# Transformer layer: SSD and pooling mixer, convolutional gated FFN, gated embedding

A Trainium2 kernel in Tile, and a series of changes to it. Each change is traced through the code, then its result is given.

The kernel runs one layer on 256 tokens of width 2048, with the activations that meet streamed weights split into high and low F32R parts so that three matmul products per block stand in for one F32 product. `token_major` and `feature_major` stream weight blocks through `raw`, `whi` and `wlo` tiles and accumulate into 512-column `main` tiles in PSUM, while the `work` list places side jobs of the SSD and pooling branches between weight blocks. Large SBUF tiles share 13 slots of tag `pg`, and transposes (the warm-up aside) and small products share two `misc` PSUM tiles. Waits come from tracked reads and writes of tiles in code order, and a tile whose tag has no free slot waits until an earlier tile's last reader is done. `tc.issue_after` adds issue-order edges only, for loads not marked `ahead`, the first weight splits and some side work.

## The inputs

The reference program's inputs, by name, type and shape:

~~~text
x: float32 [1, 256, 2048]
p: float32 [1, 1, 256, 256]
mix_norm_pre: float32 [1, 2048]
mix_norm_post: float32 [1, 2048]
w_in: float32 [1, 2048, 3616]
ssd_conv_w: float32 [1, 5, 1536]
ssd_conv_b: float32 [1, 1536]
ssd_dt_bias: float32 [1, 2, 16]
ssd_a_log: float32 [1, 2, 16]
ssd_d: float32 [1, 16]
ssd_norm: float32 [1, 1024]
pool_w: float32 [1, 4, 256, 256]
pool_scale: float32 [1, 1024]
w_out: float32 [1, 2048, 2048]
ffn_norm_pre: float32 [1, 2048]
ffn_norm_post: float32 [1, 2048]
w_ffn_up: float32 [1, 2048, 11264]
ffn_conv_w: float32 [1, 3, 5632]
ffn_conv_b: float32 [1, 5632]
w_ffn_down: float32 [1, 5632, 2048]
ple_norm_pre: float32 [1, 2048]
w_ple_gate: float32 [1, 2048, 2048]
w_ple: float32 [1, 256, 2048]
ple_norm_post: float32 [1, 2048]
~~~

## The kernel

This version passes the check below.

~~~python
from contextlib import ExitStack, nullcontext
import numpy as np
import concourse.bacc as bacc
import concourse.bass as bass
import concourse.tile as tile
from concourse import mybir
from concourse.bass_utils import run_bass_kernel_spmd
from concourse.masks import make_identity
F32 = mybir.dt.float32
F32R = mybir.dt.float32r
AF = mybir.ActivationFunctionType
ALU = mybir.AluOpType
P = 128
L = 256
D = 2048
NK = D // P
DSSD = 1024
H = 16
DFF = 5632
NF = DFF // P
DPLE = 256
WINDOWS = (2, 4, 8, 16)
EPS = 1e-6
NAMES = [
    "x", "p", "mix_norm_pre", "mix_norm_post", "w_in", "ssd_conv_w", "ssd_conv_b", "ssd_dt_bias",
    "ssd_a_log", "ssd_d", "ssd_norm", "pool_w", "pool_scale", "w_out", "ffn_norm_pre",
    "ffn_norm_post", "w_ffn_up", "ffn_conv_w", "ffn_conv_b", "w_ffn_down", "ple_norm_pre",
    "w_ple_gate", "w_ple", "ple_norm_post",
]
V_MIX, V_SCW, V_SCB, V_SN, V_PS, V_FN = 0, 16, 76, 88, 96, 104
V_FCW, V_PN, V_FCB, V_N = 120, 252, 268, 312
def pool_matrix():
    m = np.zeros((len(WINDOWS), L, L), np.float32)
    for gi, k in enumerate(WINDOWS):
        for t in range(L):
            lo, hi = max(t - k // 2, 0), min(t + (k - k // 2), L)
            m[gi, lo:hi, t] = np.float32(1.0) / np.float32(hi - lo)
            m[gi, t, t] -= 1.0
    return m
def build(nc, a, out):
    x, p = a["x"][0], a["p"][0, 0]
    w_in, w_out, w_up = a["w_in"][0], a["w_out"][0], a["w_ffn_up"][0]
    w_down, w_gate, w_ple = a["w_ffn_down"][0], a["w_ple_gate"][0], a["w_ple"][0]
    out = out[0]
    def rows(ap):
        return ap.rearrange("(n p) -> n p", p=P)
    with tile.TileContext(nc) as tc, \
            tc.tile_pool(name="const", bufs=1) as cp, \
            tc.tile_pool(name="weights", bufs=1) as wp, \
            tc.tile_pool(name="pages", bufs=1) as gp, \
            tc.tile_pool(name="small", bufs=1) as sp, \
            ExitStack() as early, \
            tc.tile_pool(name="pmain", bufs=6, space=bass.MemoryType.PSUM) as pm, \
            tc.tile_pool(name="pmisc", bufs=2, space=bass.MemoryType.PSUM) as pc:
        def ins(r):
            return getattr(r, "ins", r)
        def page(name, dtype=F32):
            return gp.tile([P, 2048], dtype, tag="pg", bufs=13, name=name)
        def mid(name, dtype=F32):
            return gp.tile([P, 1024], dtype, tag="mid", bufs=3, name=name)
        def tiny(name, n=2):
            return sp.tile([P, n], F32, tag="tiny", bufs=40, name=name)
        def main(name):
            return [pm.tile([P, 512], F32, tag="main", name=f"{name}_{i}") for i in range(2)]
        def misc(name):
            return pc.tile([P, 512], F32, tag="misc", name=name)
        def mm(o, lhsT, rhs, start, stop):
            nc.tensor.matmul(o, lhsT, rhs, start=start, stop=stop, skip_group_check=True)
        ep = early.enter_context(tc.tile_pool(name="early", bufs=1))
        mhalf = cp.tile([P, 4], F32, name="mhalf")
        nc.gpsimd.memset(mhalf, -0.5)
        ident = cp.tile([P, P], F32, name="ident")
        make_identity(nc, ident)
        nc.scalar.activation(tiny("tables", 1), mhalf[:, 0:1], AF.Exp)
        acc, acc2 = [main(f"dtu{t}") for t in range(2)], main("dtu2")
        warm = acc2[1]
        for i in range(9):
            nc.tensor.transpose(warm[:, :P], ident, ident)
        xt = [page(f"x{t}") for t in range(2)]
        vrow = page("vrow")
        vr = vrow[:, :4 * P].rearrange("p (c f) -> p c f", c=4)
        def vload(eng, ch, r0, src, n):
            eng.dma_start(vr[r0:r0 + n, ch, :], src)
        vload(nc.scalar, 0, 0, rows(a["mix_norm_pre"][0]), 16)
        last = {}
        def load(dst, src, ahead=False):
            with tc.issue_after(last["dma"]) if last and not ahead else nullcontext():
                return ins(nc.sync.dma_start(dst, src))
        def xload(c0, c1):
            for t in range(2):
                last["dma"] = load(xt[t][:, c0:c1], x[t * P:(t + 1) * P, c0:c1])
        xload(0, 256)
        vload(nc.gpsimd, 3, 0, a["ssd_conv_w"][0].rearrange("j (n p) -> (j n) p", p=P), 60)
        vload(nc.gpsimd, 3, 60, rows(a["ssd_conv_b"][0]), 12)
        vload(nc.gpsimd, 3, 72, rows(a["ssd_norm"][0]), 8)
        vload(nc.gpsimd, 3, 80, rows(a["pool_scale"][0]), 8)
        vload(nc.gpsimd, 3, 88, rows(a["ffn_norm_pre"][0]), 16)
        vload(nc.gpsimd, 1, 0, a["ffn_conv_w"][0, 0:2].rearrange("j (n p) -> (j n) p", p=P), 88)
        vload(nc.gpsimd, 2, 0, rows(a["ffn_conv_w"][0, 2]), 44)
        vload(nc.gpsimd, 2, 44, rows(a["ple_norm_pre"][0]), 16)
        vload(nc.gpsimd, 2, 60, rows(a["ffn_conv_b"][0]), 44)
        mask = ep.tile([P, 4, P], F32, name="mask")
        nc.gpsimd.dma_start(mask, a["masks"].rearrange("m p f -> p m f"))
        vt = cp.tile([P, V_N], F32, name="vt")
        dtb = ep.tile([P, 32], F32, name="dtb")
        alog = ep.tile([P, 32], F32, name="alog")
        dsk = ep.tile([P, H], F32, name="dsk")
        nc.gpsimd.dma_start(dtb, a["ssd_dt_bias"][0].rearrange("d h -> (d h)").partition_broadcast(P))
        nc.gpsimd.dma_start(alog, a["ssd_a_log"][0].rearrange("d h -> (d h)").partition_broadcast(P))
        nc.gpsimd.dma_start(dsk, a["ssd_d"][0].partition_broadcast(P))
        def vec(i):
            return vt[:, i:i + 1]
        def vturn(ch, c0, n):
            vps = misc(f"vps{ch}")
            nc.tensor.transpose(vps[:, :n], vr[:n, ch, :], ident[:n, :n])
            nc.vector.tensor_copy(vt[:, c0:c0 + n], vps[:, :n])
        vturn(0, 0, 16)
        def split(name, src, nel):
            hi = wp.tile([P, 1056], F32R, tag="whi", bufs=5, name=f"{name}h")
            lo = wp.tile([P, 1056], F32R, tag="wlo", bufs=5, name=f"{name}l")
            last["act"] = ins(nc.scalar.copy(hi[:, :nel], src))
            last["dve"] = ins(nc.vector.tensor_sub(lo[:, :nel], src, hi[:, :nel].bitcast(F32)))
            return hi, lo
        def raw(name, src, a_, b_):
            r = wp.tile([P, 2048], F32, tag="raw", bufs=3, name=name)
            last["dma"] = load(r[:, :a_ * b_].rearrange("p (a b) -> p a b", a=a_), src, True)
            return r
        class Panel:
            def __init__(self, name, nk=NK):
                self.hi = [page(f"{name}h{i}", F32R) for i in range(0, nk, 8)]
                self.lo = [page(f"{name}l{i}", F32R) for i in range(0, nk, 8)]
            def __call__(self, k):
                s = slice((k % 8) * L, (k % 8 + 1) * L)
                return self.hi[k // 8][:, s], self.lo[k // 8][:, s]
        def put(dst, src, scale):
            hi, lo = dst
            return (ins(nc.scalar.activation(hi, src, AF.Identity, scale=scale)),
                    ins(nc.vector.scalar_tensor_tensor(lo, src, scale, hi.bitcast(F32),
                                                       op0=ALU.mult, op1=ALU.subtract)))
        work = []
        def aside():
            for job in (work.pop(0) if work else ()):
                job()
        def columns(acc):
            c = 0
            for o in acc:
                yield o, c
                c += o.shape[-1]
        def token_major(name, w, c0, ks, get, acc, tail=1):
            group, nu = [], len(ks) // 2
            for u in range(nu):
                k0 = ks[2 * u]
                r = raw(f"{name}r{k0}", w[k0 * P:(k0 + 2) * P, c0:c0 + 1024]
                        .rearrange("(k p) c -> p k c", p=P), 2, 1024)
                for j in range(2):
                    group.append((k0 + j, *split(f"{name}{k0}_{j}", r[:, j * 1024:(j + 1) * 1024], 1024)))
                if nu - tail <= u < nu - 1:
                    continue
                order = [(t, o, g, q) for t in range(2) for o in columns(acc[t]) for g in group for q in range(3)] \
                    if u == nu - 1 else \
                    [(t, o, g, q) for g in group for t in range(2) for q in range(3) for o in columns(acc[t])]
                for t, (o, c), (k, wh, wl), q in order:
                    xh, xl = (v[:, t * P:(t + 1) * P] for v in get(k))
                    xx, ww = ((xh, wh), (xh, wl), (xl, wh))[q]
                    mm(o, xx, ww[:, c:c + o.shape[-1]], k == ks[0] and q == 0, k == ks[-1] and q == 2)
                group = []
                aside()
        def feature_major(name, w, c0, get, acc):
            for u in range(4):
                r = raw(f"{name}r{u}", w[u * 512:(u + 1) * 512, c0:c0 + 512]
                        .rearrange("(k p) c -> p k c", p=P), 4, 512)
                for j in range(2):
                    wh, wl = split(f"{name}{u}_{j}", r[:, j * 1024:(j + 1) * 1024], 1024)
                    for kk in range(2):
                        k = 4 * u + 2 * j + kk
                        xh, xl = get(k)
                        for f in range(4):
                            s = slice(kk * 512 + f * P, kk * 512 + (f + 1) * P)
                            for q, (ww, xx) in enumerate(((wh, xh), (wh, xl), (wl, xh))):
                                mm(acc[f // 2][:, f % 2 * L:(f % 2 + 1) * L], ww[:, s], xx,
                                   k == 0 and q == 0 and f % 2 == 0, k == NK - 1 and q == 2)
                aside()
        def rms(name, parts, scale, n=1):
            base = EPS
            for i, q in enumerate(parts):
                m = tiny(f"{name}m{i}", n)
                nc.gpsimd.tensor_scalar(m, q, scale, base, op0=ALU.mult, op1=ALU.add)
                base = m
            r = tiny(f"{name}r", n)
            nc.gpsimd.tensor_tensor(r, m, mhalf[:, :n], op=ALU.pow)
            return r
        def panel_part(name, pan, src, vcol, k0, k1):
            first = None
            for k in range(k0, k1, 2):
                ps = misc(f"{name}t{k}")
                for j in range(2):
                    for t in range(2):
                        nc.tensor.transpose(ps[:, (2 * j + t) * P:(2 * j + t + 1) * P],
                                            src[t][:, (k + j) * P:(k + j + 1) * P], ident)
                for j in range(2):
                    done = put(pan(k + j), ps[:, j * L:(j + 1) * L], vec(vcol + k + j))
                    first = first or done
            return first
        def row_rstd(name, src):
            r = []
            for t in range(2):
                q = tiny(f"{name}q{t}", 1)
                junk = page(f"{name}j{t}")
                nc.scalar.activation(junk, src[t], AF.Square, accum_out=q)
                r.append(rms(f"{name}{t}", [q], 1.0 / D))
            return r
        def along_tokens(name, r):
            rb = sp.tile([P, L], F32, tag="rb", bufs=1, name=name)
            ps = misc(f"{name}p")
            for t in range(2):
                w = mid(f"{name}w{t}")
                nc.vector.tensor_copy(w[:, :P], r[t][:, 0:1].to_broadcast([P, P]))
                mm(ps[:, t * P:(t + 1) * P], w[:, :P], ident, True, True)
            nc.vector.tensor_copy(rb, ps[:, :L])
            return rb
        def times_rows(name, acc, rb):
            o = mid(name)
            for i in range(2):
                nc.vector.tensor_tensor(o[:, i * 512:(i + 1) * 512].rearrange("p (f t) -> p f t", f=2),
                                        acc[i].rearrange("p (f t) -> p f t", f=2),
                                        rb.unsqueeze(1).to_broadcast([P, 2, L]), op=ALU.mult)
            return o
        def conv(name, acc, taps, wcol, wstep, bcol):
            cv = mid(name)
            half = taps // 2
            for f in range(4):
                o, i = cv[:, f * L:(f + 1) * L], acc[:, f * L:(f + 1) * L]
                nc.scalar.activation(o, i, AF.Identity, bias=vec(bcol + f), scale=vec(wcol + half * wstep + f))
                for j in range(taps):
                    d = j - half
                    if d == 0:
                        continue
                    lo, hi = max(0, -d), L - max(0, d)
                    nc.vector.scalar_tensor_tensor(o[:, lo:hi], i[:, lo + d:hi + d], vec(wcol + j * wstep + f),
                                                   o[:, lo:hi], op0=ALU.mult, op1=ALU.add)
            return cv
        hn = Panel("hn")
        front = panel_part("hn", hn, xt, V_MIX, 0, 2)
        for i in range(9):
            nc.tensor.transpose(warm[:, :P], xt[1][:, 128:256], ident)
        c_dt = DSSD + 1536
        for u in range(0, NK, 2):
            if u % 4 == 0 and u:
                panel_part("hn", hn, xt, V_MIX, u, u + 4)
            r = [wp.tile([P, 2048], F32, tag="raw", bufs=3, name=f"dtur{u}"), page(f"dtur{u + 1}")]
            for j in range(2):
                last["dma"] = load(r[j][:, :1056], w_in[(u + j) * P:(u + j + 1) * P, c_dt:c_dt + 1056])
                if u + j == 0:
                    xload(256, 512)
                    panel_part("hn", hn, xt, V_MIX, 2, 4)
            if u % 4 == 0 and u < 12:
                xload((u + 4) * P, (u + 8) * P)
            for j in range(2):
                k = u + j
                with tc.issue_after(front[0]), tc.issue_after(front[1]):
                    wh, wl = split(f"dtu{k}", r[j][:, :1056], 1056)
                if k == 8:
                    half = last["act"], last["dve"]
                for t in range(2):
                    xh, xl = (v[:, t * P:(t + 1) * P] for v in hn(k))
                    for q, (xx, ww) in enumerate(((xh, wh), (xh, wl), (xl, wh))):
                        for n in range(3):
                            o = acc2[t][:, :352] if n == 2 else acc[t][n][:, :352]
                            mm(o, xx, ww[:, n * 352:(n + 1) * 352], k == 0 and q == 0, k == NK - 1 and q == 2)
        with tc.issue_after(half[0]), tc.issue_after(half[1]):
            rx = row_rstd("rx", xt)
            vturn(3, 16, 104)
            vturn(1, 120, 88)
            vturn(2, 208, 104)
            m_gt, m_lt = (ep.tile([P, P], F32R, name=n) for n in ("m_gt", "m_lt"))
            nc.vector.tensor_copy(m_gt, mask[:, 2, :])
            nc.vector.tensor_copy(m_lt, mask[:, 3, :])
            aneg = ep.tile([P, 32], F32, name="aneg")
            nc.scalar.activation(aneg, alog, AF.Exp)
            nc.gpsimd.tensor_scalar(aneg, aneg, -1.0, None, op0=ALU.mult)
            pt = page("pt")
            nc.gpsimd.dma_start(pt[:, :512].rearrange("p (t c) -> p t c", t=2), p.rearrange("(t p) c -> p t c", p=P))
            pth = cp.tile([P, 2, L], F32R, name="pth")
            ptl = cp.tile([P, 2, L], F32R, name="ptl")
            ps = misc("ptp")
            for k in range(2):
                for t in range(2):
                    nc.tensor.transpose(ps[:, (2 * k + t) * P:(2 * k + t + 1) * P],
                                        pt[:, t * 256 + k * P:t * 256 + (k + 1) * P], ident)
            pflat = ps.rearrange("p (k t) -> p k t", k=2)
            nc.scalar.copy(pth, pflat)
            nc.vector.tensor_sub(ptl, pflat, pth.bitcast(F32))
        pmat = page("pmat")
        load(pmat.rearrange("p (g s t) -> p g s t", g=4, s=2),
             a["pool_matrix"].rearrange("g (s p) t -> p g s t", p=P))
        poolw = page("poolw")
        load(poolw.rearrange("p (g c d) -> p g c d", g=4, c=2),
             a["pool_w"][0].rearrange("g (c p) d -> p g c d", p=P))
        dt = ep.tile([P, 2, 32], F32, name="dt")
        ut = page("u")
        for t in range(2):
            nc.vector.scalar_tensor_tensor(dt[:, t, :], acc[t][0][:, :32], rx[t], dtb, op0=ALU.mult, op1=ALU.add)
            nc.scalar.activation(ut[:, t * 1024:t * 1024 + 320], acc[t][0][:, 32:352], AF.Identity, scale=rx[t])
            nc.vector.tensor_scalar(ut[:, t * 1024 + 320:t * 1024 + 672], acc[t][1][:, :352], rx[t], None,
                                    op0=ALU.mult)
            nc.scalar.activation(ut[:, t * 1024 + 672:(t + 1) * 1024], acc2[t][:, :352], AF.Identity, scale=rx[t])
        rxb = along_tokens("rxb", rx)
        dtf = dt.rearrange("p t h -> p (t h)")
        e1, e2, e3 = (ep.tile([P, 64], F32, name=f"sp{i}") for i in range(3))
        nc.vector.tensor_scalar(e1, dtf, -1.0, None, op0=ALU.mult)
        nc.vector.tensor_tensor(e1, e1, dtf, op=ALU.min)
        nc.scalar.activation(e1, e1, AF.Exp)
        nc.vector.tensor_scalar(e2, e1, 2.0, None, op0=ALU.add)
        nc.vector.reciprocal(e2, e2)
        nc.vector.tensor_mul(e1, e1, e2)
        nc.vector.tensor_mul(e2, e1, e1)
        nc.vector.tensor_scalar(e3, e2, 1.0 / 15.0, None, op0=ALU.mult)
        for c in (13, 11, 9, 7, 5, 3):
            nc.vector.scalar_tensor_tensor(e3, e3, 1.0 / c, e2, op0=ALU.add, op1=ALU.mult)
        nc.vector.scalar_tensor_tensor(e3, e3, 1.0, e1, op0=ALU.add, op1=ALU.mult)
        nc.vector.tensor_scalar(e3, e3, 2.0, None, op0=ALU.mult)
        nc.vector.scalar_tensor_tensor(dtf, dtf, 0.0, e3, op0=ALU.max, op1=ALU.add)
        da = ep.tile([P, 2, 32], F32, name="da")
        dah = ep.tile([P, 2, 32], F32R, name="dah")
        dal = ep.tile([P, 2, 32], F32, name="dal")
        nc.vector.tensor_tensor(da, dt, aneg.unsqueeze(1).to_broadcast([P, 2, 32]), op=ALU.mult)
        nc.vector.tensor_copy(dah, da)
        nc.vector.tensor_sub(dal, da, dah.bitcast(F32))
        dec = ep.tile([P, 4, H], F32, name="dec")
        def decays():
            dps = misc("dps")
            for i, (m, t, d) in enumerate(((2, 0, 0), (3, 1, 1), (0, 1, 0), (1, 0, 1))):
                mm(dps[:, i * H:(i + 1) * H], mask[:, m, :], da[:, t, d * H:(d + 1) * H], True, True)
            nc.scalar.activation(dec.rearrange("p a h -> p (a h)"), dps[:, :64], AF.Exp)
            for d in range(2):
                nc.gpsimd.tensor_mul(dec[:, d, :], dec[:, d, :], dt[:, d, d * H:(d + 1) * H])
        ee = [page(f"E{t}") for t in range(2)]
        steps = {}
        def seg_prep(i):
            t, q = divmod(i, 4)
            ap_ = page(f"ap{i}", F32R).rearrange("p (a h l) -> p a h l", a=4, h=4)
            for j in range(4):
                d, src = j // 2, (dah.bitcast(F32), dal)[j % 2]
                hs = slice(d * H + 4 * q, d * H + 4 * q + 4)
                nc.gpsimd.tensor_tensor(ap_[:, j], src[:, t, hs].unsqueeze(2).to_broadcast([P, 4, P]),
                                        mask[:, d, :].unsqueeze(1).to_broadcast([P, 4, P]), op=ALU.mult)
            steps[i] = ap_
        def seg(i):
            t, q = divmod(i, 4)
            sps, ap_ = misc(f"seg{i}"), steps.pop(i)
            for j in range(4):
                mm(sps, (m_gt, m_lt)[j // 2], ap_[:, j].rearrange("p h l -> p (h l)"), j == 0, j == 3)
            nc.scalar.activation(ee[t][:, q * 512:(q + 1) * 512], sps, AF.Exp)
        cat = Panel.__new__(Panel)
        cat.hi, cat.lo = [None, page("cath1", F32R)], [None, page("catl1", F32R)]
        mixt = page("mixt")
        def pool_mix(g):
            ps = misc(f"mx{g}")
            for c in range(2):
                for s, (t0, t1) in enumerate(((0, P + 8), (P - 8, L))):
                    mm(ps[:, c * L + t0:c * L + t1],
                       ut[:, s * 1024 + g * 256 + c * P:s * 1024 + g * 256 + (c + 1) * P],
                       pmat[:, (2 * g + s) * L + t0:(2 * g + s) * L + t1], s == 0, s == 1)
            nc.vector.tensor_copy(mixt[:, g * 512:(g + 1) * 512], ps)
        def pool_map(g):
            ps = misc(f"pw{g}")
            for d in range(2):
                for c in range(2):
                    mm(ps[:, d * L:(d + 1) * L], poolw[:, (2 * g + c) * 256 + d * P:(2 * g + c) * 256 + (d + 1) * P],
                       mixt[:, (2 * g + c) * L:(2 * g + c + 1) * L], c == 0, c == 1)
            for d in range(2):
                put(cat(8 + 2 * g + d), ps[:, d * L:(d + 1) * L], vec(V_PS + 2 * g + d))
        cbm = page("cbm")[:, :1536].rearrange("p (m g s l) -> p m g s l", m=3, g=2, s=2)
        xs = page("xs")
        def cb(cv, g):
            ps = misc(f"cb{g}")
            for s in range(2):
                mm(ps[:, s * L:(s + 1) * L], cv[:, g * L + s * P:g * L + (s + 1) * P],
                   cv[:, (2 + g) * L:(3 + g) * L], True, True)
            for s in range(2):
                dg = ps[:, s * L + s * P:s * L + (s + 1) * P]
                og = ps[:, s * L + (1 - s) * P:s * L + (2 - s) * P]
                for d in range(2):
                    nc.vector.scalar_tensor_tensor(cbm[:, d, g, s, :], dg, 0.25, mask[:, d, :],
                                                   op0=ALU.mult, op1=ALU.mult)
                nc.scalar.activation(cbm[:, 2, g, s, :], og, AF.Copy, scale=0.25)
        def xs_turn(cv, slab):
            for t in range(2):
                ps = misc(f"xt{slab}{t}")
                for f in range(4):
                    nc.tensor.transpose(ps[:, f * P:(f + 1) * P], cv[:, f * L + t * P:f * L + (t + 1) * P], ident)
                nc.scalar.activation(xs[:, t * 1024 + slab * 512:t * 1024 + (slab + 1) * 512], ps, AF.Copy, scale=0.5)
        def xbc(slab):
            acc = main(f"xbc{slab}")
            feature_major(f"xb{slab}", w_in, DSSD + slab * 512, hn, acc)
            sc = times_rows(f"xr{slab}", acc, rxb)
            cv = conv(f"cv{slab}", sc, 5, V_SCW + 4 * slab, 12, V_SCB + 4 * slab)
            th = mid(f"th{slab}")
            nc.scalar.activation(th, cv, AF.Tanh, scale=0.5)
            nc.vector.scalar_tensor_tensor(cv, th, 1.0, cv, op0=ALU.add, op1=ALU.mult)
            return cv
        def weigh(t, g):
            w = mid(f"w{t}{g}")
            nc.gpsimd.tensor_tensor(w.rearrange("p (h l) -> p h l", h=8),
                                    cbm[:, 1, g, t, :].unsqueeze(1).to_broadcast([P, 8, P]),
                                    dt[:, t, H + 8 * g:H + 8 * g + 8].unsqueeze(2).to_broadcast([P, 8, P]),
                                    op=ALU.mult)
            for h in range(8):
                nc.vector.scalar_tensor_tensor(w[:, h * P:(h + 1) * P], cbm[:, 0, g, t, :],
                                               dt[:, t, 8 * g + h:8 * g + h + 1], w[:, h * P:(h + 1) * P],
                                               op0=ALU.mult, op1=ALU.add)
            es = ee[t][:, g * 1024:(g + 1) * 1024]
            nc.vector.tensor_mul(es, es, w)
        def by_head(ap_, n=H):
            return ap_.rearrange("p (h c) -> p h c", h=n)
        def far(t):
            xd[t] = page(f"xd{t}")[:, :1024]
            nc.gpsimd.tensor_tensor(by_head(xd[t]), by_head(xs[:, t * 1024:(t + 1) * 1024]),
                                    dec[:, t, :].unsqueeze(2).to_broadcast([P, H, 64]), op=ALU.mult)
        def skip(t):
            nc.gpsimd.tensor_tensor(by_head(y[:, t * 1024:(t + 1) * 1024]), by_head(xs[:, t * 1024:(t + 1) * 1024]),
                                    dsk.unsqueeze(2).to_broadcast([P, H, 64]), op=ALU.mult)
        def mix(t, g):
            c0 = t * 1024 + g * 512
            s = 1 - t
            po = misc(f"yo{t}{g}")
            mm(po, cbm[:, 2, g, s, :], xd[s][:, g * 512:(g + 1) * 512], True, True)
            tm = mid(f"ym{t}{g}")[:, :512]
            nc.vector.tensor_tensor(by_head(tm, 8), by_head(po, 8),
                                    dec[:, 2 + s, 8 * g:8 * g + 8].unsqueeze(2).to_broadcast([P, 8, 64]), op=ALU.mult)
            nc.gpsimd.tensor_add(y[:, c0:c0 + 512], y[:, c0:c0 + 512], tm)
            pd = misc(f"yd{t}{g}")
            for h in range(8):
                mm(pd[:, h * 64:(h + 1) * 64], ee[t][:, (8 * g + h) * P:(8 * g + h + 1) * P],
                   xs[:, c0 + h * 64:c0 + (h + 1) * 64], True, True)
            nc.vector.tensor_add(y[:, c0:c0 + 512], y[:, c0:c0 + 512], pd)
        def job(f, *args):
            return lambda: f(*args)
        xd = {}
        work.extend([
            [job(seg_prep, 0)],
            [job(seg_prep, 1), job(pool_mix, 0), job(pool_mix, 1)],
            [job(seg_prep, 2), job(pool_mix, 2), job(pool_mix, 3), job(decays)],
            [job(seg_prep, 3), job(seg, 0)],
        ])
        bc = xbc(2)
        work.extend([
            [job(seg_prep, 4), job(seg, 1), job(pool_map, 0), job(pool_map, 1)],
            [job(seg_prep, 5), job(seg, 2), job(cb, bc, 0), job(cb, bc, 1)],
            [job(seg_prep, 6), job(seg, 3), job(pool_map, 2), job(pool_map, 3)],
            [job(seg_prep, 7), job(seg, 4), job(weigh, 0, 0)],
        ])
        xa = xbc(0)
        work.extend([
            [job(seg, 5), job(weigh, 0, 1)],
            [job(seg, 6), job(xs_turn, xa, 0)],
            [job(seg, 7), job(weigh, 1, 0)],
            [job(weigh, 1, 1)],
        ])
        xb = xbc(1)
        y = page("y")
        work.extend([
            [],
            [],
            [],
            [job(xs_turn, xb, 1)],
            [job(far, 1), job(skip, 0), job(far, 0), job(skip, 1)],
            [job(mix, 0, 0)],
            [job(mix, 0, 1), job(mix, 1, 0)],
            [job(mix, 1, 1)],
        ])
        zacc = [main(f"z{t}") for t in range(2)]
        token_major("z", w_in, 0, list(range(NK)), hn, zacc)
        assert not work
        zt = page("zt")
        rz = [tiny(f"rz{t}", 3) for t in range(2)]
        for t in range(2):
            nc.gpsimd.tensor_scalar(rz[t][:, 0:1], rx[t], 0.5, None, op0=ALU.mult)
            nc.gpsimd.tensor_mul(rz[t][:, 1:2], rz[t][:, 0:1], rz[t][:, 0:1])
            nc.gpsimd.tensor_scalar(rz[t][:, 1:2], rz[t][:, 1:2], 2.0 / DSSD, None, op0=ALU.mult)
            zs = zt[:, t * 1024:(t + 1) * 1024]
            ys = y[:, t * 1024:(t + 1) * 1024]
            ss = tiny(f"ss{t}")
            for g in range(2):
                yg = ys[:, g * 512:(g + 1) * 512]
                zg = zs[:, g * 512:(g + 1) * 512]
                nc.scalar.activation(zg, zacc[t][g], AF.Tanh, scale=rz[t][:, 0:1])
                nc.vector.scalar_tensor_tensor(zg, zg, 1.0, zacc[t][g], op0=ALU.add, op1=ALU.mult)
                nc.vector.tensor_mul(yg, yg, zg)
                nc.scalar.activation(zg, yg, AF.Square, accum_out=ss[:, g:g + 1])
            r = rms(f"yn{t}", [ss], rz[t][:, 1:2], n=2)
            nc.gpsimd.tensor_scalar(r, r, rz[t][:, 0:1], None, op0=ALU.mult)
            for g in range(2):
                yg = ys[:, g * 512:(g + 1) * 512]
                nc.vector.tensor_scalar(yg, yg, r[:, g:g + 1], None, op0=ALU.mult)
        cat.hi[0], cat.lo[0] = page("cath0", F32R), page("catl0", F32R)
        def y_turn(k):
            ps = misc(f"yt{k}")
            for j in range(2):
                for t in range(2):
                    nc.tensor.transpose(ps[:, (2 * j + t) * P:(2 * j + t + 1) * P],
                                        y[:, t * 1024 + (k + j) * P:t * 1024 + (k + j + 1) * P], ident)
            for j in range(2):
                put(cat(k + j), ps[:, j * L:(j + 1) * L], vec(V_SN + k + j))
        work.extend([[], [], [job(y_turn, 0), job(y_turn, 2)], [job(y_turn, 4), job(y_turn, 6)]])
        def gload(name, src):
            g = cp.tile([P, D], F32, tag="gain", name=name)
            load(g, src.partition_broadcast(P))
            return g
        def sublayer(name, w, ks, get, gain, h, vnext):
            mg = [page(f"{name}m{t}") for t in range(2)]
            sq = [[], []]
            for half in range(2):
                acc = [main(f"{name}a{half}{t}") for t in range(2)]
                token_major(f"{name}{half}", w, half * 1024, ks, get, acc)
                for t in range(2):
                    for n in range(2):
                        q = tiny(f"{name}q{t}{half}{n}", 1)
                        junk = sp.tile([P, 512], F32, tag="junk", bufs=1, name=f"{name}j{t}{half}{n}")
                        c = slice(half * 1024 + n * 512, half * 1024 + (n + 1) * 512)
                        b = acc[t][n]
                        nc.scalar.activation(junk, b, AF.Square, accum_out=q)
                        nc.vector.tensor_mul(mg[t][:, c], b, gain[:, c])
                        sq[t].append(q)
            r = [rms(f"{name}{t}", sq[t], 1.0 / D) for t in range(2)]
            pan = Panel(f"{name}x")
            for c in range(4):
                s = slice(c * 512, (c + 1) * 512)
                for t in range(2):
                    nc.vector.scalar_tensor_tensor(h[t][:, s], mg[t][:, s], r[t], h[t][:, s],
                                                   op0=ALU.mult, op1=ALU.add)
                panel_part(f"{name}x", pan, h, vnext, 4 * c, 4 * c + 4)
            return pan
        def ple(half):
            pl = page(f"pl{half}")
            acc = [main(f"ple{half}{t}") for t in range(2)]
            token_major(f"ple{half}", w_ple, half * 1024, [0, 1], lambda k: (pth[:, k, :], ptl[:, k, :]), acc)
            for t in range(2):
                for n in range(2):
                    nc.scalar.activation(pl[:, t * 1024 + n * 512:t * 1024 + (n + 1) * 512], acc[t][n],
                                         AF.Copy, scale=0.5)
            return pl
        early.close()
        lp = early.enter_context(tc.tile_pool(name="late", bufs=1))
        h = [page(f"h{t}") for t in range(2)]
        for t in range(2):
            load(h[t], x[t * P:(t + 1) * P, :])
        hf = sublayer("wo", w_out, list(range(8, 16)) + list(range(8)), cat, gload("gmix", a["mix_norm_post"][0]), h,
                      V_FN)
        pl = [ple(0)]
        rf = row_rstd("rf", h)
        rfb = along_tokens("rfb", rf)
        hid = [page(f"hid{i}") for i in range(6)]
        for s in range(DFF // 512):
            ga, va = main(f"ga{s}"), main(f"va{s}")
            feature_major(f"ug{s}", w_up, s * 512, hf, ga)
            sc = times_rows(f"gr{s}", ga, rfb)
            cv = conv(f"fc{s}", sc, 3, V_FCW + 4 * s, NF, V_FCB + 4 * s)
            nc.scalar.activation(cv, cv, AF.Gelu_apprx_tanh)
            nc.gpsimd.tensor_tensor(cv.rearrange("p (f t) -> p f t", f=4), cv.rearrange("p (f t) -> p f t", f=4),
                                    rfb.unsqueeze(1).to_broadcast([P, 4, L]), op=ALU.mult)
            feature_major(f"uv{s}", w_up, DFF + s * 512, hf, va)
            for i in range(2):
                c0 = (s % 2) * 1024 + i * 512
                nc.vector.tensor_mul(hid[s // 2][:, c0:c0 + 512], cv[:, i * 512:(i + 1) * 512], va[i])
        cur = {}
        def get_hid(k):
            if k % 2 == 0:
                t = lp.tile([P, 1024], F32R, tag="hs", bufs=2, name=f"hs{k}")
                src = hid[k // 8][:, (k % 8) * L:(k % 8 + 2) * L]
                nc.scalar.copy(t[:, :512], src)
                nc.vector.tensor_sub(t[:, 512:], src, t[:, :512].bitcast(F32))
                cur["t"] = t
            o = (k % 2) * L
            return cur["t"][:, o:o + L], cur["t"][:, 512 + o:512 + o + L]
        hcache = {}
        def hid_get(k):
            if k not in hcache:
                hcache.clear()
                k0 = k - k % 2
                hcache[k0], hcache[k0 + 1] = get_hid(k0), get_hid(k0 + 1)
            return hcache[k]
        hp = sublayer("dn", w_down, list(range(NF)), hid_get, gload("gffn", a["ffn_norm_post"][0]), h, V_PN)
        pl.append(ple(1))
        rp = row_rstd("rp", h)
        rh = [tiny(f"rh{t}", 1) for t in range(2)]
        for t in range(2):
            nc.gpsimd.tensor_scalar(rh[t], rp[t], 0.5, None, op0=ALU.mult)
        gple = gload("gple", a["ple_norm_post"][0])
        vg = [page(f"vg{t}") for t in range(2)]
        sq = [[], []]
        ro = {}
        def finish(t, cs):
            if t not in ro:
                ro[t] = rms(f"go{t}", sq[t], 1.0 / D)
            r = ro[t]
            for c in cs:
                s = slice(c * 512, (c + 1) * 512)
                if c == 2:
                    nc.scalar.activation(vg[t][:, s], vg[t][:, s], AF.Identity, scale=r)
                    nc.gpsimd.tensor_add(vg[t][:, s], vg[t][:, s], h[t][:, s])
                else:
                    nc.vector.scalar_tensor_tensor(vg[t][:, s], vg[t][:, s], r, h[t][:, s],
                                                   op0=ALU.mult, op1=ALU.add)
                nc.sync.dma_start(out[t * P:(t + 1) * P, s], vg[t][:, s])
        for half in range(2):
            acc = [main(f"gt{half}{t}") for t in range(2)]
            if half == 1:
                acc[1] = acc[1][:1] + [acc[1][1][:, :256], main("gtz")[0][:, :256]]
            token_major(f"gt{half}", w_gate, half * 1024, list(range(NK)), hp, acc, 1 + half)
            for t in range(2):
                for n, (o, c0) in enumerate(columns(acc[t])):
                    c1 = c0 + o.shape[-1]
                    c = slice(half * 1024 + c0, half * 1024 + c1)
                    th = mid(f"gth{half}{t}{n}")
                    v = th[:, :c1 - c0]
                    nc.scalar.activation(v, o, AF.Tanh, scale=rh[t])
                    nc.vector.scalar_tensor_tensor(v, v, 1.0, pl[half][:, t * 1024 + c0:t * 1024 + c1],
                                                   op0=ALU.add, op1=ALU.mult)
                    q = tiny(f"gq{t}{half}{n}", 1)
                    nc.scalar.activation(th[:, 512:512 + c1 - c0], v, AF.Square, accum_out=q)
                    nc.vector.tensor_mul(vg[t][:, c], v, gple[:, c])
                    sq[t].append(q)
                    if half == 1 and (t, n) == (1, 0):
                        finish(0, (3,))
                if half == 1:
                    finish(t, (0, 1, 2) if t == 0 else (0, 1, 2, 3))
def constants():
    j = np.arange(P)[:, None]
    l = np.arange(P)[None, :]
    masks = np.stack([j <= l, j >= l, j > l, j < l]).astype(np.float32)
    return {"masks": masks, "pool_matrix": pool_matrix()}
def kernel(**inputs):
    nc = bacc.Bacc("TRN2", target_bir_lowering=False, num_devices=1)
    arrays = {n: np.ascontiguousarray(inputs[n]) for n in NAMES}
    arrays.update(constants())
    aps = {n: nc.dram_tensor(n, v.shape, mybir.dt.from_np(v.dtype), kind="ExternalInput").ap()
           for n, v in arrays.items()}
    out = nc.dram_tensor("out", (1, L, D), F32, kind="ExternalOutput").ap()
    build(nc, aps, out)
    r = run_bass_kernel_spmd(nc, [arrays], core_ids=[0])
    return r.results[0]["out"]
~~~

## The check

Each version is built for the chip and then run in the instruction-level simulator with its race detector on. The run must end, and the outputs must be finite and agree with the reference within bounds. A version can fail by a data race (a PSUM bank conflict among them), a semaphore race, a deadlock, NaN or inf, wrong values, a read of memory that it has not written, or a refusal by the build. The simulator fills memory that was never written with NaN and refuses most reads of bytes that still belong to an earlier tile. Tile gives a tile its slot at its first write; tiles of one tag take their slots in the order in which the code first writes them, while other ready work may be reordered; a deadlock over slots is found when the kernel is built.

## Change 1, to the kernel above

This one passes the check and is taken as given; a later change starts from it.

~~~diff
--- before.py
+++ after.py
@@ -37,7 +37,7 @@
             m[gi, lo:hi, t] = np.float32(1.0) / np.float32(hi - lo)
             m[gi, t, t] -= 1.0
     return m
-def build(nc, a, out):
+def build(nc, a, out, tap=None):
     x, p = a["x"][0], a["p"][0, 0]
     w_in, w_out, w_up = a["w_in"][0], a["w_out"][0], a["w_ffn_up"][0]
     w_down, w_gate, w_ple = a["w_ffn_down"][0], a["w_ple_gate"][0], a["w_ple"][0]
~~~

## Change 2, on top of change 1

This one passes the check and is taken as given; later changes start from it.

~~~diff
--- before.py
+++ after.py
@@ -42,6 +42,7 @@
     w_in, w_out, w_up = a["w_in"][0], a["w_out"][0], a["w_ffn_up"][0]
     w_down, w_gate, w_ple = a["w_ffn_down"][0], a["w_ple_gate"][0], a["w_ple"][0]
     out = out[0]
+    tap = tap or (lambda n, ap: None)
     def rows(ap):
         return ap.rearrange("(n p) -> n p", p=P)
     with tile.TileContext(nc) as tc, \
@@ -320,6 +321,7 @@
         nc.vector.scalar_tensor_tensor(e3, e3, 1.0, e1, op0=ALU.add, op1=ALU.mult)
         nc.vector.tensor_scalar(e3, e3, 2.0, None, op0=ALU.mult)
         nc.vector.scalar_tensor_tensor(dtf, dtf, 0.0, e3, op0=ALU.max, op1=ALU.add)
+        tap("dt", dtf)
         da = ep.tile([P, 2, 32], F32, name="da")
         dah = ep.tile([P, 2, 32], F32R, name="dah")
         dal = ep.tile([P, 2, 32], F32, name="dal")
@@ -547,6 +549,7 @@
             load(h[t], x[t * P:(t + 1) * P, :])
         hf = sublayer("wo", w_out, list(range(8, 16)) + list(range(8)), cat, gload("gmix", a["mix_norm_post"][0]), h,
                       V_FN)
+        tap("h1", h[0])
         pl = [ple(0)]
         rf = row_rstd("rf", h)
         rfb = along_tokens("rfb", rf)
@@ -563,6 +566,7 @@
             for i in range(2):
                 c0 = (s % 2) * 1024 + i * 512
                 nc.vector.tensor_mul(hid[s // 2][:, c0:c0 + 512], cv[:, i * 512:(i + 1) * 512], va[i])
+        tap("hid0", hid[0])
         cur = {}
         def get_hid(k):
             if k % 2 == 0:
@@ -581,6 +585,7 @@
                 hcache[k0], hcache[k0 + 1] = get_hid(k0), get_hid(k0 + 1)
             return hcache[k]
         hp = sublayer("dn", w_down, list(range(NF)), hid_get, gload("gffn", a["ffn_norm_post"][0]), h, V_PN)
+        tap("h2", h[0])
         pl.append(ple(1))
         rp = row_rstd("rp", h)
         rh = [tiny(f"rh{t}", 1) for t in range(2)]
~~~

## Change 3, on top of change 2

~~~diff
--- before.py
+++ after.py
@@ -87,10 +87,10 @@
         def load(dst, src, ahead=False):
             with tc.issue_after(last["dma"]) if last and not ahead else nullcontext():
                 return ins(nc.sync.dma_start(dst, src))
-        def xload(c0, c1):
+        def xload(c):
             for t in range(2):
-                last["dma"] = load(xt[t][:, c0:c1], x[t * P:(t + 1) * P, c0:c1])
-        xload(0, 256)
+                last["dma"] = load(xt[t][:, c * 512:(c + 1) * 512], x[t * P:(t + 1) * P, c * 512:(c + 1) * 512])
+        xload(0)
         vload(nc.gpsimd, 3, 0, a["ssd_conv_w"][0].rearrange("j (n p) -> (j n) p", p=P), 60)
         vload(nc.gpsimd, 3, 60, rows(a["ssd_conv_b"][0]), 12)
         vload(nc.gpsimd, 3, 72, rows(a["ssd_norm"][0]), 8)
@@ -142,11 +142,6 @@
         def aside():
             for job in (work.pop(0) if work else ()):
                 job()
-        def columns(acc):
-            c = 0
-            for o in acc:
-                yield o, c
-                c += o.shape[-1]
         def token_major(name, w, c0, ks, get, acc, tail=1):
             group, nu = [], len(ks) // 2
             for u in range(nu):
@@ -157,13 +152,14 @@
                     group.append((k0 + j, *split(f"{name}{k0}_{j}", r[:, j * 1024:(j + 1) * 1024], 1024)))
                 if nu - tail <= u < nu - 1:
                     continue
-                order = [(t, o, g, q) for t in range(2) for o in columns(acc[t]) for g in group for q in range(3)] \
+                order = [(t, n, g, q) for t in range(2) for n in range(2) for g in group for q in range(3)] \
                     if u == nu - 1 else \
-                    [(t, o, g, q) for g in group for t in range(2) for q in range(3) for o in columns(acc[t])]
-                for t, (o, c), (k, wh, wl), q in order:
+                    [(t, n, g, q) for g in group for t in range(2) for q in range(3) for n in range(2)]
+                for t, n, (k, wh, wl), q in order:
                     xh, xl = (v[:, t * P:(t + 1) * P] for v in get(k))
                     xx, ww = ((xh, wh), (xh, wl), (xl, wh))[q]
-                    mm(o, xx, ww[:, c:c + o.shape[-1]], k == ks[0] and q == 0, k == ks[-1] and q == 2)
+                    mm(acc[t][n], xx, ww[:, n * 512:(n + 1) * 512],
+                       k == ks[0] and q == 0, k == ks[-1] and q == 2)
                 group = []
                 aside()
         def feature_major(name, w, c0, get, acc):
@@ -190,9 +186,9 @@
             r = tiny(f"{name}r", n)
             nc.gpsimd.tensor_tensor(r, m, mhalf[:, :n], op=ALU.pow)
             return r
-        def panel_part(name, pan, src, vcol, k0, k1):
+        def panel_chunk(name, pan, src, vcol, c):
             first = None
-            for k in range(k0, k1, 2):
+            for k in (4 * c, 4 * c + 2):
                 ps = misc(f"{name}t{k}")
                 for j in range(2):
                     for t in range(2):
@@ -241,21 +237,18 @@
                                                    o[:, lo:hi], op0=ALU.mult, op1=ALU.add)
             return cv
         hn = Panel("hn")
-        front = panel_part("hn", hn, xt, V_MIX, 0, 2)
+        front = panel_chunk("hn", hn, xt, V_MIX, 0)
         for i in range(9):
-            nc.tensor.transpose(warm[:, :P], xt[1][:, 128:256], ident)
+            nc.tensor.transpose(warm[:, :P], xt[1][:, 384:512], ident)
         c_dt = DSSD + 1536
         for u in range(0, NK, 2):
             if u % 4 == 0 and u:
-                panel_part("hn", hn, xt, V_MIX, u, u + 4)
+                panel_chunk("hn", hn, xt, V_MIX, u // 4)
             r = [wp.tile([P, 2048], F32, tag="raw", bufs=3, name=f"dtur{u}"), page(f"dtur{u + 1}")]
             for j in range(2):
                 last["dma"] = load(r[j][:, :1056], w_in[(u + j) * P:(u + j + 1) * P, c_dt:c_dt + 1056])
-                if u + j == 0:
-                    xload(256, 512)
-                    panel_part("hn", hn, xt, V_MIX, 2, 4)
             if u % 4 == 0 and u < 12:
-                xload((u + 4) * P, (u + 8) * P)
+                xload(u // 4 + 1)
             for j in range(2):
                 k = u + j
                 with tc.issue_after(front[0]), tc.issue_after(front[1]):
@@ -531,7 +524,7 @@
                 for t in range(2):
                     nc.vector.scalar_tensor_tensor(h[t][:, s], mg[t][:, s], r[t], h[t][:, s],
                                                    op0=ALU.mult, op1=ALU.add)
-                panel_part(f"{name}x", pan, h, vnext, 4 * c, 4 * c + 4)
+                panel_chunk(f"{name}x", pan, h, vnext, c)
             return pan
         def ple(half):
             pl = page(f"pl{half}")
@@ -610,20 +603,17 @@
                 nc.sync.dma_start(out[t * P:(t + 1) * P, s], vg[t][:, s])
         for half in range(2):
             acc = [main(f"gt{half}{t}") for t in range(2)]
-            if half == 1:
-                acc[1] = acc[1][:1] + [acc[1][1][:, :256], main("gtz")[0][:, :256]]
             token_major(f"gt{half}", w_gate, half * 1024, list(range(NK)), hp, acc, 1 + half)
             for t in range(2):
-                for n, (o, c0) in enumerate(columns(acc[t])):
-                    c1 = c0 + o.shape[-1]
-                    c = slice(half * 1024 + c0, half * 1024 + c1)
+                for n in range(2):
+                    c = slice(half * 1024 + n * 512, half * 1024 + (n + 1) * 512)
                     th = mid(f"gth{half}{t}{n}")
-                    v = th[:, :c1 - c0]
-                    nc.scalar.activation(v, o, AF.Tanh, scale=rh[t])
-                    nc.vector.scalar_tensor_tensor(v, v, 1.0, pl[half][:, t * 1024 + c0:t * 1024 + c1],
+                    v = th[:, :512]
+                    nc.scalar.activation(v, acc[t][n], AF.Tanh, scale=rh[t])
+                    nc.vector.scalar_tensor_tensor(v, v, 1.0, pl[half][:, t * 1024 + n * 512:t * 1024 + (n + 1) * 512],
                                                    op0=ALU.add, op1=ALU.mult)
                     q = tiny(f"gq{t}{half}{n}", 1)
-                    nc.scalar.activation(th[:, 512:512 + c1 - c0], v, AF.Square, accum_out=q)
+                    nc.scalar.activation(th[:, 512:], v, AF.Square, accum_out=q)
                     nc.vector.tensor_mul(vg[t][:, c], v, gple[:, c])
                     sq[t].append(q)
                     if half == 1 and (t, n) == (1, 0):
~~~

The change loads `xt` in 512-column chunks, builds panels four blocks at a time with `panel_chunk`, and computes the last gate quarter as one 512-column accumulator, dropping `columns`. Two things are to be checked: whether every `xt` column is loaded by an `xload` that precedes its first reader in the code, and whether `acc[t][n]` and its `v` slices cover each output column exactly once.

`xload(c)` writes columns `c * 512:(c + 1) * 512` of both `xt` tiles. `xload(0)` stands before `front = panel_chunk("hn", hn, xt, V_MIX, 0)`, which transposes blocks 0 to 3, columns 0 to 511; the warm-up reads `xt[1][:, 384:512]`, inside that chunk. `xload(u // 4 + 1)` runs at u = 0, 4 and 8 for chunks 1, 2 and 3, and the `panel_chunk` calls at u = 4, 8 and 12 read those chunks. `row_rstd("rx", xt)` follows the loop. Every read has its write earlier in the code, so the read waits for it.

`main` returns two 512-column tiles, each one 2 KiB bank, so a `start` clears no neighbour. `mm` pairs `acc[t][n]` with `ww[:, n * 512:(n + 1) * 512]`, and a half takes four of the six `main` slots.

In the epilogue `c` runs over four disjoint quarters of 2048 columns per `t`. `v` fills `th[:, :512]`, the square goes to `th[:, 512:]` of the 1024-column tile, and `sq[t]` has its four entries before `finish` reads them. Each output column is covered once.

Verdict: it passes the check.

Result: the version passed the check.

## Change 4, on top of change 2

~~~diff
--- before.py
+++ after.py
@@ -157,13 +157,14 @@
                     group.append((k0 + j, *split(f"{name}{k0}_{j}", r[:, j * 1024:(j + 1) * 1024], 1024)))
                 if nu - tail <= u < nu - 1:
                     continue
-                order = [(t, o, g, q) for t in range(2) for o in columns(acc[t]) for g in group for q in range(3)] \
+                order = [(t, n, g, q) for t in range(2) for n in range(2) for g in group for q in range(3)] \
                     if u == nu - 1 else \
-                    [(t, o, g, q) for g in group for t in range(2) for q in range(3) for o in columns(acc[t])]
-                for t, (o, c), (k, wh, wl), q in order:
+                    [(t, n, g, q) for g in group for t in range(2) for q in range(3) for n in range(2)]
+                for t, n, (k, wh, wl), q in order:
                     xh, xl = (v[:, t * P:(t + 1) * P] for v in get(k))
                     xx, ww = ((xh, wh), (xh, wl), (xl, wh))[q]
-                    mm(o, xx, ww[:, c:c + o.shape[-1]], k == ks[0] and q == 0, k == ks[-1] and q == 2)
+                    mm(acc[t][n], xx, ww[:, n * 512:(n + 1) * 512],
+                       k == ks[0] and q == 0, k == ks[-1] and q == 2)
                 group = []
                 aside()
         def feature_major(name, w, c0, get, acc):
@@ -190,9 +191,9 @@
             r = tiny(f"{name}r", n)
             nc.gpsimd.tensor_tensor(r, m, mhalf[:, :n], op=ALU.pow)
             return r
-        def panel_part(name, pan, src, vcol, k0, k1):
+        def panel_chunk(name, pan, src, vcol, c):
             first = None
-            for k in range(k0, k1, 2):
+            for k in (4 * c, 4 * c + 2):
                 ps = misc(f"{name}t{k}")
                 for j in range(2):
                     for t in range(2):
@@ -241,19 +242,18 @@
                                                    o[:, lo:hi], op0=ALU.mult, op1=ALU.add)
             return cv
         hn = Panel("hn")
-        front = panel_part("hn", hn, xt, V_MIX, 0, 2)
+        front = panel_chunk("hn", hn, xt, V_MIX, 0)
         for i in range(9):
             nc.tensor.transpose(warm[:, :P], xt[1][:, 128:256], ident)
         c_dt = DSSD + 1536
         for u in range(0, NK, 2):
             if u % 4 == 0 and u:
-                panel_part("hn", hn, xt, V_MIX, u, u + 4)
+                panel_chunk("hn", hn, xt, V_MIX, u // 4)
             r = [wp.tile([P, 2048], F32, tag="raw", bufs=3, name=f"dtur{u}"), page(f"dtur{u + 1}")]
             for j in range(2):
                 last["dma"] = load(r[j][:, :1056], w_in[(u + j) * P:(u + j + 1) * P, c_dt:c_dt + 1056])
                 if u + j == 0:
                     xload(256, 512)
-                    panel_part("hn", hn, xt, V_MIX, 2, 4)
             if u % 4 == 0 and u < 12:
                 xload((u + 4) * P, (u + 8) * P)
             for j in range(2):
@@ -531,7 +531,7 @@
                 for t in range(2):
                     nc.vector.scalar_tensor_tensor(h[t][:, s], mg[t][:, s], r[t], h[t][:, s],
                                                    op0=ALU.mult, op1=ALU.add)
-                panel_part(f"{name}x", pan, h, vnext, 4 * c, 4 * c + 4)
+                panel_chunk(f"{name}x", pan, h, vnext, c)
             return pan
         def ple(half):
             pl = page(f"pl{half}")
@@ -610,20 +610,17 @@
                 nc.sync.dma_start(out[t * P:(t + 1) * P, s], vg[t][:, s])
         for half in range(2):
             acc = [main(f"gt{half}{t}") for t in range(2)]
-            if half == 1:
-                acc[1] = acc[1][:1] + [acc[1][1][:, :256], main("gtz")[0][:, :256]]
             token_major(f"gt{half}", w_gate, half * 1024, list(range(NK)), hp, acc, 1 + half)
             for t in range(2):
-                for n, (o, c0) in enumerate(columns(acc[t])):
-                    c1 = c0 + o.shape[-1]
-                    c = slice(half * 1024 + c0, half * 1024 + c1)
+                for n in range(2):
+                    c = slice(half * 1024 + n * 512, half * 1024 + (n + 1) * 512)
                     th = mid(f"gth{half}{t}{n}")
-                    v = th[:, :c1 - c0]
-                    nc.scalar.activation(v, o, AF.Tanh, scale=rh[t])
-                    nc.vector.scalar_tensor_tensor(v, v, 1.0, pl[half][:, t * 1024 + c0:t * 1024 + c1],
+                    v = th[:, :512]
+                    nc.scalar.activation(v, acc[t][n], AF.Tanh, scale=rh[t])
+                    nc.vector.scalar_tensor_tensor(v, v, 1.0, pl[half][:, t * 1024 + n * 512:t * 1024 + (n + 1) * 512],
                                                    op0=ALU.add, op1=ALU.mult)
                     q = tiny(f"gq{t}{half}{n}", 1)
-                    nc.scalar.activation(th[:, 512:512 + c1 - c0], v, AF.Square, accum_out=q)
+                    nc.scalar.activation(th[:, 512:], v, AF.Square, accum_out=q)
                     nc.vector.tensor_mul(vg[t][:, c], v, gple[:, c])
                     sq[t].append(q)
                     if half == 1 and (t, n) == (1, 0):
~~~

The change replaces `panel_part` with the four-block `panel_chunk`, keeps the existing `xload` ranges, and drops the 256-column split of the last gate accumulator. Two things are to be checked: whether `acc[1]` in the second gate half covers its 1024 columns with the `main` slots available, and whether each `panel_chunk` call on `xt` reads only columns that an earlier `xload` has written.

`main` returns two tiles of 512 columns, so `acc[1]` in the second half spans 1024 columns without a third tile. The two `t` values need four of the six `main` slots. `mm` and the epilogue both step through `n * 512`, so every gate column is accumulated and read once. This place holds.

`xload(0, 256)` is the only load of `xt` that stands before `front = panel_chunk("hn", hn, xt, V_MIX, 0)`. That call loops over k = 0 and k = 2. At k = 0 it transposes columns 0 to 255, which are loaded. At k = 2 it transposes blocks 2 and 3, columns 256 to 511, of both `xt` tiles.

Those columns are written by `xload(256, 512)`, which stands later, inside the loop at `u + j == 0`. A dependency follows code order, so the transposes do not wait for that load; the load waits for them. The pages `x0` and `x1` still hold the NaN fill there. The `misc` tile of k = 2 receives only NaN, and the first `put` that reads it meets a non-finite source.

Verdict: it produces NaN or inf.

Result: the version produced NaN or inf.

~~~text
NonfiniteError: hnt2_140 has 32768 nan elements, 100%
~~~

## Change 5, on top of change 2

~~~diff
--- before.py
+++ after.py
@@ -157,13 +157,14 @@
                     group.append((k0 + j, *split(f"{name}{k0}_{j}", r[:, j * 1024:(j + 1) * 1024], 1024)))
                 if nu - tail <= u < nu - 1:
                     continue
-                order = [(t, o, g, q) for t in range(2) for o in columns(acc[t]) for g in group for q in range(3)] \
+                order = [(t, n, g, q) for t in range(2) for n in range(2) for g in group for q in range(3)] \
                     if u == nu - 1 else \
-                    [(t, o, g, q) for g in group for t in range(2) for q in range(3) for o in columns(acc[t])]
-                for t, (o, c), (k, wh, wl), q in order:
+                    [(t, n, g, q) for g in group for t in range(2) for q in range(3) for n in range(2)]
+                for t, n, (k, wh, wl), q in order:
                     xh, xl = (v[:, t * P:(t + 1) * P] for v in get(k))
                     xx, ww = ((xh, wh), (xh, wl), (xl, wh))[q]
-                    mm(o, xx, ww[:, c:c + o.shape[-1]], k == ks[0] and q == 0, k == ks[-1] and q == 2)
+                    mm(acc[t][n], xx, ww[:, n * 512:(n + 1) * 512],
+                       k == ks[0] and q == 0, k == ks[-1] and q == 2)
                 group = []
                 aside()
         def feature_major(name, w, c0, get, acc):
@@ -190,9 +191,9 @@
             r = tiny(f"{name}r", n)
             nc.gpsimd.tensor_tensor(r, m, mhalf[:, :n], op=ALU.pow)
             return r
-        def panel_part(name, pan, src, vcol, k0, k1):
+        def panel_chunk(name, pan, src, vcol, c):
             first = None
-            for k in range(k0, k1, 2):
+            for k in (4 * c, 4 * c + 2):
                 ps = misc(f"{name}t{k}")
                 for j in range(2):
                     for t in range(2):
@@ -241,19 +242,18 @@
                                                    o[:, lo:hi], op0=ALU.mult, op1=ALU.add)
             return cv
         hn = Panel("hn")
-        front = panel_part("hn", hn, xt, V_MIX, 0, 2)
+        front = panel_chunk("hn", hn, xt, V_MIX, 0)
         for i in range(9):
             nc.tensor.transpose(warm[:, :P], xt[1][:, 128:256], ident)
         c_dt = DSSD + 1536
         for u in range(0, NK, 2):
             if u % 4 == 0 and u:
-                panel_part("hn", hn, xt, V_MIX, u, u + 4)
+                panel_chunk("hn", hn, xt, V_MIX, u // 4)
             r = [wp.tile([P, 2048], F32, tag="raw", bufs=3, name=f"dtur{u}"), page(f"dtur{u + 1}")]
             for j in range(2):
                 last["dma"] = load(r[j][:, :1056], w_in[(u + j) * P:(u + j + 1) * P, c_dt:c_dt + 1056])
                 if u + j == 0:
                     xload(256, 512)
-                    panel_part("hn", hn, xt, V_MIX, 2, 4)
             if u % 4 == 0 and u < 12:
                 xload((u + 4) * P, (u + 8) * P)
             for j in range(2):
@@ -355,7 +355,10 @@
             nc.scalar.activation(ee[t][:, q * 512:(q + 1) * 512], sps, AF.Exp)
         cat = Panel.__new__(Panel)
         cat.hi, cat.lo = [None, page("cath1", F32R)], [None, page("catl1", F32R)]
-        mixt = page("mixt")
+        mixt = page("mixth", F32R), page("mixtl", F32R)
+        pwh, pwl = page("poolwh", F32R), page("poolwl", F32R)
+        nc.scalar.copy(pwh, poolw)
+        nc.vector.tensor_sub(pwl, poolw, pwh.bitcast(F32))
         def pool_mix(g):
             ps = misc(f"mx{g}")
             for c in range(2):
@@ -363,13 +366,17 @@
                     mm(ps[:, c * L + t0:c * L + t1],
                        ut[:, s * 1024 + g * 256 + c * P:s * 1024 + g * 256 + (c + 1) * P],
                        pmat[:, (2 * g + s) * L + t0:(2 * g + s) * L + t1], s == 0, s == 1)
-            nc.vector.tensor_copy(mixt[:, g * 512:(g + 1) * 512], ps)
+            xh, xl = (v[:, g * 512:(g + 1) * 512] for v in mixt)
+            nc.scalar.copy(xh, ps)
+            nc.vector.tensor_sub(xl, ps, xh.bitcast(F32))
         def pool_map(g):
             ps = misc(f"pw{g}")
             for d in range(2):
                 for c in range(2):
-                    mm(ps[:, d * L:(d + 1) * L], poolw[:, (2 * g + c) * 256 + d * P:(2 * g + c) * 256 + (d + 1) * P],
-                       mixt[:, (2 * g + c) * L:(2 * g + c + 1) * L], c == 0, c == 1)
+                    s = slice((2 * g + c) * 256 + d * P, (2 * g + c) * 256 + (d + 1) * P)
+                    xh, xl = (v[:, (2 * g + c) * L:(2 * g + c + 1) * L] for v in mixt)
+                    for q, (ww, xx) in enumerate(((pwh, xh), (pwh, xl), (pwl, xh))):
+                        mm(ps[:, d * L:(d + 1) * L], ww[:, s], xx, c == 0 and q == 0, c == 1 and q == 2)
             for d in range(2):
                 put(cat(8 + 2 * g + d), ps[:, d * L:(d + 1) * L], vec(V_PS + 2 * g + d))
         cbm = page("cbm")[:, :1536].rearrange("p (m g s l) -> p m g s l", m=3, g=2, s=2)
@@ -531,7 +538,7 @@
                 for t in range(2):
                     nc.vector.scalar_tensor_tensor(h[t][:, s], mg[t][:, s], r[t], h[t][:, s],
                                                    op0=ALU.mult, op1=ALU.add)
-                panel_part(f"{name}x", pan, h, vnext, 4 * c, 4 * c + 4)
+                panel_chunk(f"{name}x", pan, h, vnext, c)
             return pan
         def ple(half):
             pl = page(f"pl{half}")
@@ -610,20 +617,17 @@
                 nc.sync.dma_start(out[t * P:(t + 1) * P, s], vg[t][:, s])
         for half in range(2):
             acc = [main(f"gt{half}{t}") for t in range(2)]
-            if half == 1:
-                acc[1] = acc[1][:1] + [acc[1][1][:, :256], main("gtz")[0][:, :256]]
             token_major(f"gt{half}", w_gate, half * 1024, list(range(NK)), hp, acc, 1 + half)
             for t in range(2):
-                for n, (o, c0) in enumerate(columns(acc[t])):
-                    c1 = c0 + o.shape[-1]
-                    c = slice(half * 1024 + c0, half * 1024 + c1)
+                for n in range(2):
+                    c = slice(half * 1024 + n * 512, half * 1024 + (n + 1) * 512)
                     th = mid(f"gth{half}{t}{n}")
-                    v = th[:, :c1 - c0]
-                    nc.scalar.activation(v, o, AF.Tanh, scale=rh[t])
-                    nc.vector.scalar_tensor_tensor(v, v, 1.0, pl[half][:, t * 1024 + c0:t * 1024 + c1],
+                    v = th[:, :512]
+                    nc.scalar.activation(v, acc[t][n], AF.Tanh, scale=rh[t])
+                    nc.vector.scalar_tensor_tensor(v, v, 1.0, pl[half][:, t * 1024 + n * 512:t * 1024 + (n + 1) * 512],
                                                    op0=ALU.add, op1=ALU.mult)
                     q = tiny(f"gq{t}{half}{n}", 1)
-                    nc.scalar.activation(th[:, 512:512 + c1 - c0], v, AF.Square, accum_out=q)
+                    nc.scalar.activation(th[:, 512:], v, AF.Square, accum_out=q)
                     nc.vector.tensor_mul(vg[t][:, c], v, gple[:, c])
                     sq[t].append(q)
                     if half == 1 and (t, n) == (1, 0):
~~~

The change uses four-block `panel_chunk` calls and 512-column gate accumulators, and splits `poolw` and `mixt` into high and low pages for three-product matmuls in `pool_map`. Two things are to be checked: whether the 13 `pg` slots suffice for all pages live together, in first-write order, and whether the `xt` columns read by each `panel_chunk` call are written by an earlier `xload`.

Once `nc.vector.tensor_sub(pwl, poolw, pwh.bitcast(F32))` frees `poolw`, eight `pg` pages are live: four of `hn`, `pmat`, `ut`, `pwh` and `pwl`. `ap0`, `ap1`, two `mixt` pages and `ap2` make 13. `pool_mix(3)` frees `pmat` and `ut`; `ap3` and `E0` refill them. `seg(0)` frees `ap0` for `ap4`, `seg(1)` frees `ap1`, and `pool_map(0)` gives that slot to `cath1`. Its `put` then needs a 14th page, `catl1`.

The next page to be freed is `ap2`, by `seg(2)`. Its `misc` tile comes after those of `pool_map(0)` and `pool_map(1)`, which hold both `misc` slots until their `put` calls have written `catl1`. So `catl1` waits for `ap2`, `ap2` for `seg(2)`, `seg(2)` for a `misc` slot, and that slot for `catl1`. The other 12 holders are released only by later work.

`panel_chunk("hn", hn, xt, V_MIX, 0)` reads columns 0 to 511, while only `xload(0, 256)` precedes it. That second fault would show when the kernel runs; the slot circle is found earlier, at the build.

Verdict: it deadlocks.

Result: the version deadlocked.

~~~text
DeadlockException: Deadlock detected!
Tile catl1_698 (needed by I-1115, InstTensorScalarPtr from kernel.py::139) is waiting for a slot of tag 'pg' of pool 'pages' (bufs=13); all of that tag's slots are held by E0_695, ap2_907, ap3_992, ap4_1090, cath1_697, hnh0_127, hnh8_128, hnl0_129, hnl8_130, mixth_699, mixtl_700, poolwh_701, poolwl_702.
Tile seg2_1198 (needed by I-1199, InstMatmult from kernel.py::69) is waiting for a slot of tag 'misc' of pool 'pmisc' (bufs=2); all of that tag's slots are held by pw0_1101, pw1_1118.
Tile z4_1h_1835 (needed by I-1837, InstTensorCopy from kernel.py::122) is waiting for a slot of tag 'whi' of pool 'weights' (bufs=5); all of that tag's slots are held by z0_0h_1763, z0_1h_1767, z2_0h_1797, z2_1h_1801, z4_0h_1831.
[cut]
~~~
